# A change to a kernel

A Trainium2 kernel in raw Bass. Each change is traced through the code before it is run; then its result is given, and at the end why.

## The inputs

From the reference program:

~~~python
D_MODEL = 1024
BATCH = 1
SEQ = 512
DEPTH = 2
DEC_BATCH = 8
DEC_SEQ = 4
PAST_LEN = 2048
PAGE_SIZE = 128
N_MIXERS = 2
N_LRU_LAYERS = (DEPTH + 1) // 2
N_SWA_LAYERS = DEPTH // 2
D_RNN = D_MODEL
LRU_BLOCKS = 8
LRU_BLOCK = D_RNN // LRU_BLOCKS
CONV_W = 4
LRU_C = 8.0
N_HEADS = 16
HEAD_DIM = 64
N_KV_HEADS = 2
GROUP = N_HEADS // N_KV_HEADS
WINDOW = 128
BLK = WINDOW
QKV_DIM = (N_HEADS + 2 * N_KV_HEADS) * HEAD_DIM
D_FF = 4 * D_MODEL
ALPHA = (2.0 * DEPTH) ** 0.25
BETA = (8.0 * DEPTH) ** -0.25
LN_EPS = 1e-5
kernel_name = 'hybrid_rglru_swa_sink_decoder_step'
~~~

The reference program's inputs, by name, type and shape:

~~~text
x_prompt: float32 [1, 512, 1024]
x_sample: float32 [8, 4, 1024]
state_lru_h: float32 [1, 8, 1024]
state_lru_conv: float32 [1, 8, 3, 1024]
cache_swa_k: float32 [1, 8, 128, 2, 64]
cache_swa_v: float32 [1, 8, 128, 2, 64]
lru_w_x: float32 [1, 1024, 1024]
lru_b_x: float32 [1, 1024]
lru_w_y: float32 [1, 1024, 1024]
lru_b_y: float32 [1, 1024]
lru_conv_w: float32 [1, 4, 1024]
lru_conv_b: float32 [1, 1024]
lru_w_ga: float32 [1, 8, 128, 128]
lru_b_ga: float32 [1, 8, 128]
lru_w_gi: float32 [1, 8, 128, 128]
lru_b_gi: float32 [1, 8, 128]
lru_lam: float32 [1, 1024]
lru_w_out: float32 [1, 1024, 1024]
lru_b_out: float32 [1, 1024]
swa_w_qkv: float32 [1, 1024, 1280]
swa_b_qkv: float32 [1, 1280]
swa_sinks: float32 [1, 16]
swa_w_o: float32 [1, 1024, 1024]
swa_b_o: float32 [1, 1024]
mlp_w_up: float32 [2, 1024, 4096]
mlp_w_down: float32 [2, 4096, 1024]
ln1_g: float32 [2, 1024]
ln1_b: float32 [2, 1024]
ln2_g: float32 [2, 1024]
ln2_b: float32 [2, 1024]
~~~

## The kernel

This version passes the check below. Parts that the changes do not touch are left out, as marked.

~~~python
import numpy as np
import concourse.bass as bass
from concourse import mybir
from contextlib import ExitStack
F32 = mybir.dt.float32
F32R = mybir.dt.float32r
ALU = mybir.AluOpType
ACT = mybir.ActivationFunctionType
AX = mybir.AxisListType
D = 1024
SEQ, DEC_B, DEC_T = 512, 8, 4
NS = DEC_B * DEC_T
TOK = SEQ + NS
KT = D // 128
# ... lines 15 to 23 left out
HALF = [(0, 256), (256, TOK - 256)]
HW = TOK - 256
# ... lines 26 to 36 left out
def tile_pos(L, h, m):
    return 16 * L + 8 * h + m
TILES = (0, 1, 2, 4, 5, 6, 3, 7, 8, 12, 9, 16, 13, 10, 14, 11, 15)
DEC = TILES.index(16)
# ... lines 41 to 45 left out
BANKS = 8
def build(nc, xp_t, xs_t, vec, w_y, w_x, w_ga, w_gi, w_out, w_qkv, w_o, w_up, w_down,
          ck_t, cache_k, cache_v, y_t, small, k_p, v_p, k_s, v_s):
    ctx = ExitStack()
    with ctx:
        top = [nc.sbuf_base]
        def place(name, shape, dt, at=None):
            size = int(np.prod(shape[1:])) * 4
            if at is None:
                at = (top[0] + 31) // 32 * 32
                top[0] = at + size
            t = nc.alloc_sbuf_tensor_at(name, shape, dt, offset=at)
            t_at[name] = at
            return t
        t_at = {}
# ... lines 61 to 74 left out
        ones = place("ones", [128, 128], F32)
# ... lines 76 to 82 left out
        th_g = place("th_g", [128, 2, HW], F32)
        decay = place("decay", [128, 2, HW], F32)
        u = place("u", [128, 2, 3 + 256], F32)
        us = place("us", [128, 2, DEC_B, 3 + DEC_T], F32)
# ... lines 87 to 92 stand in the diff
        msq = place("msq", [128, HW], F32, t_at["decay"])
        relu = place("relu", [128, 2, HW], F32, t_at["xc_even"])
        h_sq = place("h_sq", [128, 2, HW], F32, t_at["th_g"])
# ... lines 96 to 98 left out
        h22 = place("h22", [128, 2, HW], F32, t_at["decay"])
# ... lines 100 to 132 left out
        bank = ctx.enter_context(nc.psum_tensor("bank", [128, BANKS, 512], F32))
        def sem(name):
            return ctx.enter_context(nc.semaphore(name))
        s_vec = sem("vec_loaded")
        s_xa = [sem(f"x_half_a_loaded_{k}") for k in range(4)]
        s_xb = sem("x_half_b_loaded")
        s_arrived = [sem(f"slab_arrived_{i}") for i in range(STAGES)]
        s_whi, s_wlo = sem("slab_hi_done"), sem("slab_lo_done")
        s_unit = sem("unit_done")
        s_evA, s_evV = sem("read_by_scalar"), sem("read_by_vector")
        s_xhi, s_xlo, s_res0 = sem("x_hi_done"), sem("x_lo_done"), sem("residual_ready")
        s_const = sem("constants_ready")
        s_sp, s_spe = sem("softplus_in"), sem("softplus_exp")
        s_dv = sem("derived_ready")
        s_halo, s_conv = sem("halo_ready"), sem("conv_done")
        s_xchi, s_xclo = sem("xc_hi_done"), sem("xc_lo_done")
        s_root, s_gated = sem("root_ready"), sem("gated_ready")
        s_scan, s_p = sem("scan_done"), sem("product_ready")
# ... lines 151 to 156 stand in the diff
        s_hhi, s_hsq, s_hlo = sem("hidden_hi"), sem("hidden_sq"), sem("hidden_lo")
        s_tsum = sem("weight_sum_ready")
        s_ssum = sem("token_sum_ready")
        s_scaled = sem("residual_scaled")
        s_shi, s_slo = sem("token_sum_hi_done"), sem("token_sum_lo_done")
        s_cache = sem("cache_loaded")
        s_tok = sem("token_major_transposed")
        s_tokc = sem("token_major_copied")
        s_sc, s_sm, s_max = sem("scores_done"), sem("scores_masked"), sem("max_ready")
        s_exp, s_den, s_nrm = sem("exp_done"), sem("denominators_ready"), sem("probs_normed")
        s_pt, s_pt_read = sem("probs_transposed"), sem("probs_t_copied")
        s_pv, s_ohi, s_olo = sem("values_done"), sem("mixed_hi"), sem("mixed_lo")
        s_rows, s_rowsc = sem("decode_rows_done"), sem("decode_rows_copied")
        s_fin, s_finsq, s_finvar = sem("final_sums_done"), sem("final_mean_squared"), sem("final_variance_ready")
        s_finstd, s_diag, s_finroot = sem("final_deviation_ready"), sem("diagonal_ready"), sem("final_root_spread")
        s_yfin = sem("y_out_vector")
        s_out, s_kept, s_kv_kept = sem("trunk_written"), sem("states_written"), sem("new_keys_values_written")
        s_seqA, s_seqV, s_seqP = sem("scalar_order"), sem("vector_order"), sem("pool_order")
        block = ctx.enter_context(nc.Block())
        def psum(l, c, p, t):
            n = chunk_unit(l, c, {P1: 6, P6: 6, P7: 6, P4: 6, P5: 4, P3: 4, P2: 2}[p])
            return bank[:, (n + t) % BANKS, :]
# ... lines 179 to 182 left out
        mark = {}
        special = {}
        def plan(name, who, banks=()):
            mark[name] = len(reader)
# ... lines 187 to 189 left out
        def bank_of(n):
            return special[n] if n in special else n % BANKS
# ... lines 192 to 201 left out
        def plan_tiles(name, L, banks=()):
            plan((name, L, 0), "V" * 8, banks)
            plan((name, L, 1, 0), "V" * ahead(L))
            plan(("ln", L, 0), "AV")
            plan((name, L, 1, 1), "V" * (8 - ahead(L)))
        def plan_mlp(l):
            plan(("ln", 2 * l, 1), "AV")
# ... lines 209 to 211 left out
            plan(("ln", 2 * l + 1, 0), "AV")
            plan(("last_rest", l), "A" * 3 + "V" * 8)
        def chunk_unit(l, c, at):
            if c == 0:
                return mark[("first", l)] + at
            if c < CHUNKS - 1:
                return mark[("loop", l)] + 32 * (c - 1) + at
            return mark[("last", l)] + at if at < 13 else mark[("last_rest", l)] + at - 13
# ... lines 220 to 228 left out
        def unit_of(name, L, h, m):
            if name == "down":
                return down_unit(L // 2, CHUNKS - 1, h, m)
            if h == 0:
                return mark[(name, L, 0)] + m
            return mark[(name, L, 1, 0)] + m if m < ahead(L) else mark[(name, L, 1, 1)] + m - ahead(L)
        plan_tiles("o", 0)
        plan_mlp(0)
        plan(("ln", 1, 1), "AV")
        plan(("qkv", 0, 0), "AAAA")
        plan(("qkv", 1, 0), "AAAA")
        ab = [(mark[("qkv", 0, 0)] + k) % BANKS for k in range(BANKS)]
# ... lines 241 to 245 left out
        plan(("qkv", 2, 1), "AA", FILL[0:2])
        def qkv_unit(g, h, t):
            return mark[("qkv", 1, 1, 2)] + t - 2 if (g, h) == (1, 1) and t >= 2 else mark[("qkv", g, h)] + t
# ... lines 249 to 254 stand in the diff
        uv = [w_up[l].rearrange("(k p) c -> p k c", p=128) for l in range(2)]
        dwv = [w_down[l].rearrange("(k p) c -> p k c", p=128) for l in range(2)]
        def quad(view, g, j):
# ... lines 258 to 284 left out
        def plan_mlp_jobs(l):
# ... lines 286 to 289 left out
            for c in range(1, CHUNKS - 1):
                ring[0] = w0 + 8 * c
                b = [arrive() for _ in range(4)]
                d = [arrive() for _ in range(4)]
# ... lines 294 to 324 left out
        for p in range(4):
            frees(("pair", p), mark[("y", 2 * p + 1)] + 2)
# ... lines 327 to 365 left out
        def _(sp):
# ... lines 367 to 372 left out
            def load(j, src):
                if emptied[j] is not None:
                    sp.wait_ge(s_wlo, emptied[j] + 1)
# ... lines 376 to 382 left out
            def load_down(l, c, i=0):
                for k, emptier in enumerate((T2, T3, T4, B22)):
                    sp.wait_ge(s_wlo, i * SPLITS + (split_no(l, c, emptier) + 1))
# ... lines 386 to 389 left out
            def load_blocks(l, c, i=0, freed=None):
                for b in range(4):
                    sp.wait_ge(s_wlo, i * SPLITS + freed[b])
# ... lines 393 to 423 left out
            for p in range(4):
# ... lines 425 to 432 left out
                sp.wait_ge(s_wlo, emptied[j] + 1)
# ... lines 434 to 478 left out
        def _(act):
# ... lines 480 to 485 left out
            def split(js):
                for j in js:
                    hi, _, raw = split_targets(j)
                    kind, w = jobs[j]
                    act.wait_ge(s_arrived[where[j][0]], where[j][1])
                    if kind == "w" and w >= SLOTS:
                        act.wait_ge(s_unit, free_at[w - SLOTS])
                    if kind == "g" and j >= 14:
                        act.wait_ge(s_unit, mark[("gate", 2 * ((j - 4) // 5) - 3)] + 4)
                    A(hi, raw, ACT.Copy).then_inc(s_whi, 1)
            def split_in(l, c, k, freed, i=0):
                j = split_no(l, c, k)
                hi, _, raw = split_targets(j)
                if k in SUMS:
                    act.wait_ge(s_tsum, i * 4 + (4 * ((CHUNKS - 2) * l + c - 1) + SUMS.index(k) + 1))
                else:
                    act.wait_ge(s_arrived[where[j][0]], i * 32 + where[j][1])
                act.wait_ge(s_unit, i * 32 + freed)
                A(hi, raw, ACT.Copy).then_inc(s_whi, 1)
            def unit(n):
                act.wait_ge(s_unit, n + 1)
# ... lines 507 to 550 left out
            def chain_root(s, last):
                _, n = HALF[s % 2]
                act.wait_ge(s_seqA, last)
                A(th_r[:, :, :n], th_r[:, :, :n], ACT.Sqrt).then_inc(s_root, 1)
            def chain_hi(s):
                p, (c0, n) = s // 2, HALF[s % 2]
                act.wait_ge(s_p, s + 1)
                A(m_hi[:, 2 * p:2 * p + 2, c0:c0 + n], z[:, s % 2, :, :n], ACT.Copy).then_inc(s_phi, 1)
# ... lines 559 to 566 left out
            def gelu(s, t):
                p, (_, n) = s // 2, HALF[s % 2]
                A(z[:, s % 2, t, :n], unit(mark[("y", s)] + t)[:, :n], ACT.Gelu_apprx_tanh,
                  bias=V("b_y", 2 * p + t)).then_inc(s_evA, 1)
            def gelu_in(t):
                A(z[:, 1, t, :], unit(mark[("y", 7)] + t)[:, :HW], ACT.Identity, bias=V("b_y", 6 + t))\
                    .then_inc(s_evA, 1)
            for s in range(8):
                h, (_, n) = s % 2, HALF[s % 2]
# ... lines 576 to 602 left out
                if s >= 1:
                    act.wait_ge(s_unit, mark[("gate", s - 1)] + 4)
                A(xc_hi[:, :, :n], xc[s % 2][:, :, :n], ACT.Copy).then_inc(s_xchi, 1)
# ... lines 606 to 621 left out
            def square(L, h, m):
                c0, n = HALF[h]
                pos = tile_pos(L, h, m)
                act.wait_ge(s_evV, read_by(unit_of("down" if L % 2 else "o", L, h, m) + 1, "V"))
                if pos >= 2:
                    act.wait_ge(s_s2, pos - 1)
# ... lines 628 to 631 left out
            act.wait_ge(s_evA, read_by(mark[("y", 7)] + 2, "A"))
# ... lines 633 to 636 left out
            def norm_stats(L, h):
                _, n = HALF[h]
                m0 = mark[("ln", L, h)]
                idx = 2 * L + h
                if idx:
                    act.wait_ge(s_xhat, 4 * idx)
# ... lines 643 to 648 stand in the diff
                for k in range(KT):
                    act.wait_ge(s_xhat, 4 * idx + k // 2 + 1)
                    g, b = V("ln_g", L * KT + k), V("ln_b", L * KT + k)
# ... lines 652 to 659 left out
            def tiles(L, early, late):
# ... lines 661 to 664 left out
                for m in range(4 if L == 0 else KT, KT):
                    split(early[m:m + 1])
# ... lines 667 to 676 left out
            def up(l, q, c=0, i=0):
# ... lines 678 to 680 left out
                act.wait_ge(s_unit, i * 24 + (n0 + 1))
                act.wait_ge(s_hsq, i * 8 + (t0 + 1))
                A(relu[:, q % 2, :n], bank[:, n0 % BANKS, :n], ACT.Relu).then_inc(s_evA, 1)
                act.wait_ge(s_evA, i * 8 + read_by(n0 + 1, "A"))
                A(m_hi[:, q % 4, c0:c0 + n], relu[:, q % 2, :n], ACT.Square).then_inc(s_hhi, 1)
            def token_sum(l, n, hi, raw):
                act.wait_ge(s_ssum, 4 * l + n)
                A(hi, raw, ACT.Copy).then_inc(s_shi, 1)
            def keep(l, c, i, p, t, dst):
                n0 = chunk_unit(l, c, p + t)
                act.wait_ge(s_unit, i * 32 + (n0 + 1))
                A(dst, psum(l, c, p, t)[:, 0:dst.shape[1]], ACT.Copy).then_inc(s_evA, 1)
            def hidden(l, c, i, n, t, h, ready):
                c0, w = HALF[h]
                act.wait_ge(*ready)
                A(m_hi[:, t:t + 2, c0:c0 + w], (h11, h12, h21, h22)[n][:, :, 0:w], ACT.Copy).then_inc(s_hhi, 2)
            def chunk(l, c, i=0):
# ... lines 698 to 723 left out
                act.wait_ge(s_unit, i * 32 + product_done(l, c, P4))
                b0 = chunk_unit(l, c, 6) % BANKS
# ... lines 726 to 733 left out
            def scale_residual(l, h):
                c0, n = HALF[h]
                if h == 0:
                    act.wait_ge(s_ylo, 8 * 4 * l + 8)
                else:
                    act.wait_ge(s_ssum, 4 * l + 3)
                for t in range(4):
                    a = acc[:, 2 * t:2 * t + 2, c0:c0 + n]
                    A(a, a, ACT.Copy, scale=ALPHA).then_inc(s_scaled, 1)
            def mlp(l):
# ... lines 744 to 770 left out
                split(range(j7, j7 + 4))
                for q in range(4):
                    for k in ((0, 1), (2,), (3,), ())[q]:
                        split([j7 + 4 + k])
# ... lines 775 to 780 stand in the diff
                up(l, 6, CHUNKS - 1)
                gj = job_at[("qkv", 0)][0]
                def beside(t):
                    if t == 1:
# ... lines 785 to 797 left out
            def qkv(g, h, ts=range(4)):
                c0, n = HALF[h]
                for t in ts:
# ... lines 801 to 805 left out
                    else:
                        bq = dv[:, 4, i - 2:i - 1]
                        if h == 1:
                            ordered(A(q_s[:, :, i - 2, :], src[:, 256:n].rearrange("p (b t) -> p b t", t=DEC_T),
                                      ACT.Identity, bias=bq, scale=HD ** -0.5))
# ... lines 811 to 817 stand in the diff
            norm_apply(1, 1, lambda t: qkv(1, 0, [t]))
            def exponentials(o):
                w = step_width(TILES[o])
                act.wait_ge(s_max, o + 1)
# ... lines 822 to 825 left out
            def take_transposes(o):
# ... lines 827 to 829 left out
                ins = A(probs_t[:, o % 2, 0, :], bank[:, TRANS[0], :], ACT.Copy)
                if step_width(TILES[o]) > WIN:
                    ordered(ins)
                    rows = NS if TILES[o] == 16 else 128
                    ins = A(probs_t[0:rows, o % 2, 1, :], bank[0:rows, TRANS[1], :], ACT.Copy)
                ins.then_inc(s_pt_read, 1)
            def take_mixed(o):
                act.wait_ge(s_pv, o + 1)
                dst, src = mixed(o, x_hi)
                A(dst, src, ACT.Copy).then_inc(s_ohi, 1)
# ... lines 840 to 854 left out
            A(v_tok[:, :, :], bank[:, FILL[0], :].rearrange("p (n d) -> p n d", n=NB), ACT.Copy).then_inc(s_tokc, 1)
            act.wait_ge(s_tok, 2)
            A(k_tok[:, :], bank[:, FILL[1], 0:128], ACT.Copy).then_inc(s_tokc, 1)
            A(kv_new[:, :, :], bank[0:NS, FILL[1], 128:384].rearrange("p (n d) -> p n d", n=2), ACT.Copy)\
# ... lines 859 to 862 left out
            for o in range(2, 17):
# ... lines 864 to 872 left out
                if o == DEC:
                    act.wait_ge(s_rows, 1)
                    A(rows16[:, :, :, :], bank[:, PV[o % 2], 0:256].rearrange("p (v b d) -> p v b d", v=2, b=2),
                      ACT.Copy).then_inc(s_rowsc, 1)
# ... lines 877 to 891 left out
        def _(dve):
# ... lines 893 to 898 left out
            def split(js):
                for j in js:
                    hi, lo, raw = split_targets(j)
                    dve.wait_ge(s_whi, j + 1)
                    vt.tensor_tensor(lo, raw, hi.bitcast(F32), ALU.subtract).then_inc(s_wlo, 1)
            def split_in(l, c, k, i=0):
# ... lines 905 to 907 left out
                vt.tensor_tensor(lo, raw, hi.bitcast(F32), ALU.subtract).then_inc(s_wlo, 1)
            def weight_sum(l, c, k, i=0):
# ... lines 910 to 917 left out
                if k != T1:
                    dve.wait_ge(s_tsum, i * 4 + (n + SUMS.index(k)))
                if k == T1 and c > 1:
                    dve.wait_ge(s_wlo, i * SPLITS + (split_no(l, c - 1, T1) + 1))
                if k in (T2, T4):
                    dve.wait_ge(s_wlo, i * SPLITS + (split_no(l, c, B11 if k == T2 else B21) + 1))
                vt.tensor_tensor(dst, a, b, ALU.subtract).then_inc(s_tsum, 1)
            def halves(k):
                return x_hi[:, k:k + 4, 0:256].bitcast(F32), x_lo[:, k:k + 4, 0:256].bitcast(F32)
            def token_sums_12(l):
# ... lines 928 to 934 left out
                vt.tensor_tensor(raw_b[:, :, 0:256], raw_b[:, :, 0:256], lo, ALU.subtract).then_inc(s_ssum, 1)
            def token_sum_3(l, part):
                hi, lo = halves(0)
                if part == 0:
# ... lines 939 to 941 left out
                    vt.tensor_tensor(raw_a[:, :, 0:256], acc[:, 0:4, 256:512], hi, ALU.subtract).then_inc(s_seqV, 1)
                else:
                    dve.wait_ge(s_seqV, seq[0])
                    vt.tensor_tensor(raw_a[:, :, 0:256], raw_a[:, :, 0:256], lo, ALU.subtract).then_inc(s_ssum, 1)
# ... lines 946 to 950 left out
            def token_lo(l, n, lo, hi, raw):
                dve.wait_ge(s_shi, 4 * l + n)
                vt.tensor_tensor(lo, raw, hi.bitcast(F32), ALU.subtract).then_inc(s_slo, 1)
            def unit(n):
                dve.wait_ge(s_unit, n + 1)
                return bank[:, bank_of(n), :]
            def x_split(h, ks=range(4)):
                c0, n = HALF[h]
                for k in ks:
                    dve.wait_ge(s_xhi, 4 * h + k + 1)
                    vt.tensor_tensor(x_lo[:, 2 * k:2 * k + 2, c0:c0 + n], acc[:, 2 * k:2 * k + 2, c0:c0 + n],
                                     x_hi[:, 2 * k:2 * k + 2, c0:c0 + n].bitcast(F32), ALU.subtract).then_inc(s_xlo, 1)
            vt.memset(ones[:, :], 1.0 / D).then_inc(s_const, 1)
# ... lines 964 to 1009 left out
            def gated(s):
                _, n = HALF[s % 2]
                dve.wait_ge(s_evA, read_by(mark[("gate", s)] + 4, "A"))
                vt.scalar_tensor_tensor(th_g[:, :, :n], th_g[:, :, :n], 1.0, xc[s % 2][:, :, :n], ALU.add, ALU.mult)\
                    .then_inc(s_gated, 1)
            def recur(s):
# ... lines 1016 to 1044 left out
                if s < 7:
                    dve.wait_ge(s_evA, read_by(mark[("y", s)] + 2, "A"))
# ... lines 1047 to 1049 left out
            def conv_lo(s):
                n = HALF[s % 2][1]
                dve.wait_ge(s_xchi, s + 1)
                if s:
                    dve.wait_ge(s_unit, mark[("gate", s - 1)] + 4)
                vt.tensor_tensor(xc_lo[:, :, :n], xc[s % 2][:, :, :n], xc_hi[:, :, :n].bitcast(F32), ALU.subtract)\
                    .then_inc(s_xclo, 1)
            def product_lo(s):
                p, (c0, n) = s // 2, HALF[s % 2]
                dve.wait_ge(s_phi, s + 1)
                vt.tensor_tensor(m_lo[:, 2 * p:2 * p + 2, c0:c0 + n], z[:, s % 2, :, :n],
                                 m_hi[:, 2 * p:2 * p + 2, c0:c0 + n].bitcast(F32), ALU.subtract).then_inc(s_plo, 1)
# ... lines 1062 to 1065 left out
            for s in range(8):
# ... lines 1067 to 1073 left out
                dve.wait_ge(s_evA, read_by(mark[("x", s)] + 2, "A"))
# ... lines 1075 to 1126 left out
            def tile_done(L, h, m, src, n_read):
# ... lines 1128 to 1132 left out
                pos = tile_pos(L, h, m)
# ... lines 1134 to 1136 left out
                if pos:
                    dve.wait_ge(s_s1, pos)
                s1 = sums[h][0]
                if m == 0:
                    vt.tensor_copy(s1[:, :n], acc[:, m, c0:c0 + n]).then_inc(s_s1, 1)
                else:
                    vt.tensor_tensor(s1[:, :n], acc[:, m, c0:c0 + n], s1[:, :n], ALU.add).then_inc(s_s1, 1)
            def norm_stats(L, h):
                _, n = HALF[h]
                m0 = mark[("ln", L, h)]
                idx = 2 * L + h
                dve.wait_ge(s_evA, read_by(m0 + 1, "A"))
                ordered(vt.tensor_tensor(msq[:, :n], mean[:, :n], mean[:, :n], ALU.mult))
# ... lines 1150 to 1155 stand in the diff
                idx = 2 * L + h
                def pair(a, t):
                    return a[:, 2 * t:2 * t + 2, c0:c0 + n]
                def wide(a):
                    return a[:, 0:n].rearrange("p (o n) -> p o n", o=1).broadcast_to([128, 2, n])
                def low(t):
# ... lines 1162 to 1164 left out
                    vt.tensor_tensor(pair(x_lo, t), pair(acc, t), pair(x_hi, t).bitcast(F32), ALU.subtract)\
                        .then_inc(s_ylo, 2)
                for t in range(4):
                    seq[0] += 1
                    vt.tensor_tensor(pair(acc, t), pair(acc, t), wide(mean), ALU.subtract).then_inc(s_seqV, 1)
# ... lines 1170 to 1182 left out
            def tiles(name, L, early, late):
# ... lines 1184 to 1187 left out
                for m in range(4 if L == 0 else KT, KT):
                    add_tile(name, L, 0, m)
                    if m % 2:
                        split(early[m // 2:m // 2 + 1])
# ... lines 1192 to 1198 left out
            def up(l, q, c=0, i=0):
# ... lines 1200 to 1208 left out
                vt.tensor_tensor(m_lo[:, q % 4, c0:c0 + n], h_sq[:, q % 2, :n],
                                 m_hi[:, q % 4, c0:c0 + n].bitcast(F32), ALU.subtract).then_inc(s_hlo, 1)
            def accumulate(l, c, h, m, i=0):
# ... lines 1212 to 1214 left out
                dve.wait_ge(s_unit, i * 32 + (n0 + 1))
# ... lines 1216 to 1218 left out
                vt.tensor_tensor(a, bank[:, n0 % BANKS, :n], a, ALU.add).then_inc(s_evV, 1)
            def accumulate_pair(l, h, m):
                c0, n = HALF[h]
                n0 = down_unit(l, 0, h, m)
                b0 = n0 % BANKS
                a = acc[:, m:m + 2, c0:c0 + n]
                dve.wait_ge(s_unit, n0 + 2)
                dve.wait_ge(s_scaled, 8 * l + 4 * h + m // 2 + 1)
                vt.tensor_tensor(a, bank[:, b0:b0 + 2, :n], a, ALU.add).then_inc(s_evV, 2)
            def combine(l, c, i, at, p, kept, kept_at):
                n0 = chunk_unit(l, c, at)
                dve.wait_ge(s_unit, i * 32 + (n0 + 1))
# ... lines 1231 to 1239 left out
            def hidden_lo(l, c, i, n, t, h):
                c0, w = HALF[h]
                dve.wait_ge(s_hhi, i * 8 + ((CHUNKS * l + c) * 8 + 2 * n + 2))
                vt.tensor_tensor(m_lo[:, t:t + 2, c0:c0 + w], (h11, h12, h21, h22)[n][:, :, 0:w],
                                 m_hi[:, t:t + 2, c0:c0 + w].bitcast(F32), ALU.subtract).then_inc(s_hlo, 2)
# ... lines 1245 to 1295 left out
            def mlp(l):
# ... lines 1297 to 1307 left out
                def sums(t):
                    if t < 3:
                        accumulate_pair(l, 0, 2 * t + 2)
                norm_apply(2 * l, 1, sums, first_sums,
# ... lines 1312 to 1347 left out
                    accumulate(l, CHUNKS - 2, 1, m)
                for q in range(4):
                    for k in ((0, 1), (2,), (3,), ())[q]:
                        split([j7 + 4 + k])
# ... lines 1352 to 1357 stand in the diff
                def ups(t):
                    if t == 0:
                        up(l, 6, CHUNKS - 1)
                def tail(t):
# ... lines 1362 to 1366 left out
                        add_tile("down", L, 1, 2 * t - 2)
                        add_tile("down", L, 1, 2 * t - 1)
                norm_apply(L, 0, tail, ups,
# ... lines 1370 to 1375 stand in the diff
            split([o1])
            dve.wait_ge(s_res0, 2 * KT)
            add_tile("o", 0, 0, 0)
# ... lines 1379 to 1381 left out
            add_tile("o", 0, 0, 3)
            gated(7)
            recur(7)
# ... lines 1385 to 1390 stand in the diff
            def mask_max(o):
                T = TILES[o]
                w = step_width(T)
# ... lines 1394 to 1422 left out
            def mixed_lo(o):
                dve.wait_ge(s_ohi, o + 1)
                dst, src = mixed(o, x_lo)
                hi, _ = mixed(o, x_hi)
                vt.tensor_tensor(dst, src, hi.bitcast(F32), ALU.subtract).then_inc(s_olo, 1)
# ... lines 1428 to 1448 left out
            dve.wait_ge(s_wlo, job_at[("o", 1, 0)][0] + 8)
# ... lines 1450 to 1455 left out
            def centre(t):
                dve.wait_ge(s_sqt, tile_pos(3, 1, 2 * t + 1) + 1)
                seq[0] += 1
                vt.tensor_tensor(columns(t), columns(t), spread(mean_bank), ALU.subtract).then_inc(s_seqV, 1)
# ... lines 1460 to 1485 left out
        def _(pool):
# ... lines 1487 to 1496 left out
            def low_product(s):
                p, (c0, n) = s // 2, HALF[s % 2]
                pool.wait_ge(s_phi, s + 1)
                pt.tensor_tensor(m_lo[:, 2 * p:2 * p + 2, c0:c0 + n], z[:, s % 2, :, :n],
                                 m_hi[:, 2 * p:2 * p + 2, c0:c0 + n].bitcast(F32), ALU.subtract).then_inc(s_plo, 1)
# ... lines 1502 to 1506 left out
            def add_square(L, h, m):
                _, n = HALF[h]
# ... lines 1509 to 1512 left out
                if pos:
                    pool.wait_ge(s_s2, pos)
                if m == 0:
                    pt.tensor_copy(s2[:, :n], squares[:, pos % 2, :n]).then_inc(s_s2, 1)
                else:
                    pt.tensor_tensor(s2[:, :n], squares[:, pos % 2, :n], s2[:, :n], ALU.add).then_inc(s_s2, 1)
            def residual(L, h):
                c0, n = HALF[h]
                idx = 2 * L + h
                for k in range(KT):
                    a = acc[:, k, c0:c0 + n]
                    if L == 1:
                        pool.wait_ge(s_ylo, 8 * 3 + (k + 1 if h else 2))
# ... lines 1526 to 1553 left out
            pool.wait_ge(s_unit, down_unit(0, CHUNKS - 2, 0, 7) + 1)
# ... lines 1555 to 1566 left out
            def slab_lo(j):
                hi, lo, raw = split_targets(j)
                pool.wait_ge(s_whi, j + 1)
                pool.wait_ge(s_wlo, j)
                pt.tensor_tensor(lo, raw, hi.bitcast(F32), ALU.subtract).then_inc(s_wlo, 1)
# ... lines 1572 to 1589 left out
        def _(pe):
            mm = nc.tensor.matmul
            def free_bank(n):
                if n >= BANKS:
                    prev = used_before(n)
                    who = reader[prev]
                    pe.wait_ge(s_evA if who == "A" else s_evV, read_by(prev + 1, who))
            def product(n, width, pieces, gate={}):
                out = bank[:, bank_of(n), :width]
                last = len(pieces) - 1
                for k, (wh, wl, xh, xl) in enumerate(pieces):
                    if k in gate:
                        pe.wait_ge(*gate[k])
                    mm(out, wh, xh, start=(k == 0), stop=False)
                    mm(out, wh, xl, start=False, stop=False)
                    ins = mm(out, wl, xh, start=False, stop=(k == last))
                ins.then_inc(s_unit, 1)
# ... lines 1607 to 1612 left out
            def pair_unit(n, w0, t, h):
                free_bank(n)
# ... lines 1615 to 1620 left out
            def gates(s):
                p, h = s // 2, s % 2
                n = HALF[h][1]
                pe.wait_ge(s_wlo, job_at[("gates", p)][0] + 1)
                pe.wait_ge(s_xclo, s + 1)
                for t in range(2):
                    for g in range(2):
                        n0 = mark[("gate", s)] + 2 * t + g
                        free_bank(n0)
                        off = 256 * t + 128 * g
                        product(n0, n, [(gate_hi[:, p % 2, off:off + 128], gate_lo[:, p % 2, off:off + 128],
                                         xc_hi[:, t, :n], xc_lo[:, t, :n])])
# ... lines 1633 to 1638 stand in the diff
                pe.wait_ge(s_s2, tile_pos(L, h, 7) + 1)
                free_bank(n0 + 1)
                mm(bank[:, (n0 + 1) % BANKS, :n], ones[:, :], sums[h][1][:, :n], start=True, stop=True)\
                    .then_inc(s_unit, 1)
            def group_by_k(ns, h, pieces_of, ready, middle=None):
                width = HALF[h][1]
                for n in ns:
                    free_bank(n)
                for k in range(KT):
                    for on in ready(k):
                        pe.wait_ge(*on)
                    for t, n in enumerate(ns):
                        wh, wl, xh, xl = pieces_of(t)[k]
                        out = bank[:, n % BANKS, :width]
                        mm(out, wh, xh, start=(k == 0), stop=False)
                        mm(out, wh, xl, start=False, stop=False)
                        ins = mm(out, wl, xh, start=False, stop=(k == KT - 1))
                        if k == KT - 1:
                            ins.then_inc(s_unit, 1)
                    if k == 2 and middle:
                        middle()
            def group_by_half(n0, h, pieces_of, ready, middle=None, early=3):
                width = HALF[h][1]
                for t in range(4):
                    free_bank(n0 + t)
                def step(t, k):
                    wh, wl, xh, xl = pieces_of(t)[k]
                    out = bank[:, bank_of(n0 + t), :width]
                    mm(out, wh, xh, start=(k == 0), stop=False)
                    mm(out, wh, xl, start=False, stop=False)
                    ins = mm(out, wl, xh, start=False, stop=(k == KT - 1))
                    if k == KT - 1:
                        ins.then_inc(s_unit, 1)
                for k in range(4):
# ... lines 1673 to 1676 left out
                    if middle and k == early:
                        middle()
                for t in range(4):
                    for k in range(4, KT):
                        if t == 0:
# ... lines 1682 to 1687 stand in the diff
            for s in range(8):
                p, h = s // 2, s % 2
                j, w0 = job_at[("pair", p)]
                if s == 0:
# ... lines 1692 to 1694 left out
                    group_by_k(range(2), 0, pieces0,
                               lambda k: ((s_xlo, k // 2 + 1), (s_wlo, k // 4 + 1)))
                else:
                    if s == 1:
                        pe.wait_ge(s_xlo, 8)
                    pe.wait_ge(s_wlo, j + 2)
                    for t in range(2):
                        pair_unit(mark[("x", s)] + t, w0, t, h)
                if s:
                    gates(s - 1)
                pe.wait_ge(s_wlo, j + 4)
                for t in range(2):
                    pair_unit(mark[("y", s)] + t, w0 + 2, t, h)
            def one_step(n0, t, k, h, pieces_of):
                wh, wl, xh, xl = pieces_of(t)[k]
                out = bank[:, (n0 + t) % BANKS, :HALF[h][1]]
                mm(out, wh, xh, start=(k == 0), stop=False)
                mm(out, wh, xl, start=False, stop=False)
                ins = mm(out, wl, xh, start=False, stop=(k == KT - 1))
                if k == KT - 1:
                    ins.then_inc(s_unit, 1)
            def two_tiles(n0, pieces_of):
                for t in range(2):
                    free_bank(n0 + t)
# ... lines 1719 to 1724 left out
            def first_tiles(n0, j, pieces_of):
                def step(t, k):
                    one_step(n0, t, k, 0, pieces_of)
                for pair in ((0, 1), (2, 3)):
                    for t in pair:
                        free_bank(n0 + t)
                    for k in range(KT - 2):
                        pe.wait_ge(s_wlo, j + 1 + k // 2)
# ... lines 1733 to 1736 left out
                pe.wait_ge(s_wlo, j + 4)
# ... lines 1738 to 1741 left out
            def late_tile(m):
                j, w0 = job_at[("o", 1, m // 4)]
                n0 = unit_of("o", 2, 0, m)
                pe.wait_ge(s_wlo, j + 4)
                pe.wait_ge(s_olo, 8)
                free_bank(n0)
                product(n0, HALF[0][1], quad_pieces(w0, m % 4, 0))
            def project(l):
                L = 2 * l
                src = (m_hi, m_lo) if l == 0 else (x_hi, x_lo)
                for h in range(l, 2):
                    for m in range(KT):
                        j, w0 = job_at[("o", l, m // 4)]
                        if l == 0 and h == 0:
# ... lines 1756 to 1758 left out
                            if m == 4:
                                group_by_half(n0, 0, lambda t: quad_pieces(w0, t, 0, *src),
                                              lambda k: ((s_wlo, j + 1 + k // 2),))
# ... lines 1762 to 1776 left out
            def down(l, c, h, w0, i=0):
# ... lines 1778 to 1781 left out
                for k in range(4):
                    pe.wait_ge(s_hlo, i * 8 + (t0 + k + 1))
                    if h == 0 and 0 < c < CHUNKS - 1:
                        pe.wait_ge(s_wlo, i * SPLITS + (split_no(l, c, DOWN[k]) + 1))
                    elif h == 0:
                        pe.wait_ge(s_wlo, slabs_of(l, c) + 5 + k)
                    for m in range(4):
# ... lines 1789 to 1793 left out
                        if k == 3:
                            ins.then_inc(s_unit, 1)
# ... lines 1796 to 1798 left out
            def up(l, c, h, w0, ts=range(4)):
                if h == 0:
                    pe.wait_ge(s_wlo, slabs_of(l, c) + 4)
# ... lines 1802 to 1805 left out
            def winograd(l, c, p, t, w0, i, k_w, width, xs, fresh, free):
# ... lines 1807 to 1816 left out
                ins.then_inc(s_unit, 3 if (p, t) == (P4, 1) else 1)
            def chunk_up(l, c, w0, i=0):
# ... lines 1819 to 1829 left out
                def weights(k_w):
                    pe.wait_ge(s_wlo, i * SPLITS + (split_no(l, c, k_w) + 1))
# ... lines 1832 to 1897 left out
            def scores(o):
# ... lines 1899 to 1904 left out
                if T < 16:
# ... lines 1906 to 1908 left out
                    for v in range(2):
                        for e in range(2):
                            ins = mm(bank[:, b0 + v, 256 * e:256 * e + w],
                                     q_tile(2 * (T % 4) + e)[HD * v:HD * v + HD, WIN * n:WIN * n + WIN],
                                     k_t[HD * v:HD * v + HD, lo:lo + w], start=True, stop=True)
                else:
                    pe.wait_ge(s_cache, 32)
                    for v in range(2):
                        for bq in range(2):
                            for j in range(4):
# ... lines 1919 to 1921 left out
                                mm(out[:, 0:WIN], qs, kc_t[HD * v:HD * v + HD, b, :], start=True, stop=True)
                                ins = mm(out[:, WIN:WIN + NS], qs, k_t[HD * v:HD * v + HD, SEQ:TOK],
# ... lines 1924 to 1936 left out
            def values(o):
# ... lines 1938 to 1945 left out
                for v in range(2):
# ... lines 1947 to 1949 left out
                    for kb, blk in enumerate(blocks):
                        ins = mm(out, v_tok[:, blk, HD * v:HD * v + HD],
# ... lines 1952 to 1954 left out
            def decode_rows():
# ... lines 1956 to 1958 left out
                for v in range(2):
                    for bq in range(2):
                        at = 256 * v + 128 * bq
                        out = bank[:, PV[o % 2], 64 * (2 * v + bq):64 * (2 * v + bq) + HD]
                        mm(out, probs_t[0:NS, o % 2, 1, at:at + 128], kv_new[:, 1, HD * v:HD * v + HD],
                           start=True, stop=False)
                        for j in range(4):
                            ins = mm(out[32 * j:32 * j + 32, :], probs_t[:, o % 2, 0, at + 32 * j:at + 32 * j + 32],
                                     vc[:, 4 * bq + j, HD * v:HD * v + HD], start=False, stop=True)
                ins.then_inc(s_rows, 1)
            def decode_columns():
                pe.wait_ge(s_rowsc, 1)
                for v in range(2):
                    for bq in range(2):
                        ins = mm(bank[HD * v:HD * v + HD, PV[DEC % 2], 128 * bq:128 * bq + 128],
                                 rows16[:, v, bq, :], ident, start=True, stop=True)
# ... lines 1975 to 1984 stand in the diff
                if g == 2:
                    pe.wait_ge(s_wlo, j + 2)
                    pair_unit(n0, w0, t, h)
                    return
# ... lines 1989 to 1995 stand in the diff
            qkv(1, 1, 0)
            scores(2)
            qkv(1, 1, 1)
# ... lines 1999 to 2033 left out
            mean_of, squares_of = sums[1]
            pe.wait_ge(s_s1, tile_pos(3, 1, 6) + 1)
            mm(bank[:, mean_bank, 0:HW], ones[:, :], mean_of[:, :], start=True, stop=False)
            pe.wait_ge(s_evV, read_by(unit_of("down", 3, 1, 7) + 1, "V"))
            mm(bank[:, mean_bank, 0:HW], ones[:, :], acc[:, KT - 1, 256:TOK], start=False, stop=True).then_inc(s_fin, 1)
            for b in range(3):
                out = bank[0:96, column_bank, b:b + 1]
                mm(out, mean_of[:, 96 * b:96 * b + 96], ones[:, 0:1], start=True, stop=False)
                ins = mm(out, acc[:, KT - 1, 256 + 96 * b:352 + 96 * b], ones[:, 0:1], start=False, stop=True)
            ins.then_inc(s_fin, 1)
            last = tile_pos(3, 1, 7)
            pe.wait_ge(s_s2, last)
            pe.wait_ge(s_sqt, last + 1)
            for b in range(3):
                out = bank[0:96, square_bank, b:b + 1]
                mm(out, squares_of[:, 96 * b:96 * b + 96], ones[:, 0:1], start=True, stop=False)
                ins = mm(out, sqt[:, last % 2, 96 * b:96 * b + 96], ones[:, 0:1], start=False, stop=True)
            ins.then_inc(s_fin, 1)
            pe.wait_ge(s_diag, 1)
            for b in range(3):
                ins = mm(bank[:, root_bank, 96 * b:96 * b + 96], ones[0:96, :], diag[:, b, :], start=True, stop=True)
# ... lines 2055 to 2125 left out
~~~

## The check

Each version is built for the chip and then run in the instruction-level simulator with its race detector on. The run must end, and the outputs must be finite and agree with the reference within bounds. A version can fail by a data race, a semaphore race, a deadlock, NaN or inf, wrong values, a read of memory that it has not written, or a refusal by the build. The simulator fills memory that was never written with NaN and refuses most reads of bytes that still belong to an earlier tile.

## Change 1, to the kernel above

~~~diff
--- before.py
+++ after.py
@@ -87,6 +87,9 @@
         sums = [[place("sum_a", [128, HW], F32, t_at["z"]), place("sumsq_a", [128, HW], F32, t_at["z"] + 4 * HW)],
                 [place("sum_b", [128, HW], F32), place("sumsq_b", [128, HW], F32)]]
         sqt = place("sqt", [128, 2, HW], F32, t_at["sq"])
+        red_lo = place("red_lo", [128, 2, HW], F32R)
+        red_hi = place("red_hi", [128, 2, HW], F32R, t_at["u"])
+        ones_r = place("ones_r", [128, 128], F32R, t_at["decay"] + 4 * HW)
         xc = [xc_at, place("xc_odd", [128, 2, HW], F32, t_at["sum_b"])]
         mean = place("mean", [128, HW], F32, t_at["th_r"])
         rstd = place("rstd", [128, HW], F32, t_at["th_r"] + 4 * HW)
@@ -151,6 +154,7 @@
         s_phi, s_plo = sem("product_hi_done"), sem("product_lo_done")
         s_gelu = sem("last_gelu_done")
         s_sqt, s_s1, s_s2 = sem("square_ready"), sem("sum_added"), sem("square_added")
+        s_redhi, s_redlo, s_ones = sem("sum_hi_done"), sem("sum_lo_done"), sem("ones_rounded")
         s_var, s_std = sem("variance_ready"), sem("deviation_ready")
         s_xhat, s_y, s_ylo, s_res = sem("normed"), sem("y_ready"), sem("y_lo_done"), sem("residual_done")
         s_yout = [sem("y_out_even"), sem("y_out_odd")]
@@ -249,6 +253,9 @@
         plan_tiles("o", 2, [FILL[m % 2] for m in range(KT)])
         plan_mlp(1)
         mean_bank, column_bank, square_bank, root_bank = (bank_of(unit_of("down", 3, 1, m)) for m in range(4))
+        SPLIT_SUMS = ((1, 0), (1, 1), (3, 0))
+        def sum_no(L, h, part):
+            return 2 * SPLIT_SUMS.index((L, h)) + part
         def read_by(n, who):
             return sum(1 for r in reader[:n] if r == who)
         yv, xv, ov, qv, pv = (w.rearrange("(k p) c -> p k c", p=128) for w in (w_y, w_x, w_out, w_qkv, w_o))
@@ -643,6 +650,14 @@
                 A(mean[:, :n], unit(m0)[:, :n], ACT.Copy).then_inc(s_evA, 1)
                 act.wait_ge(s_var, idx + 1)
                 A(rstd[:, :n], msq[:, :n], ACT.Sqrt).then_inc(s_std, 1)
+            def sum_hi(L, h, part):
+                _, n = HALF[h]
+                no = sum_no(L, h, part)
+                act.wait_ge((s_s1, s_s2)[part], tile_pos(L, h, 7) + 1)
+                if no >= 2:
+                    act.wait_ge(s_unit, mark[("ln", *SPLIT_SUMS[no // 2 - 1])] + part + 1)
+                    act.wait_ge(s_redlo, no - 1)
+                A(red_hi[:, part, :n], sums[h][part][:, :n], ACT.Copy).then_inc(s_redhi, 1)
             def norm_apply(L, h, beside=lambda t: None):
                 c0, n = HALF[h]
                 idx = 2 * L + h
@@ -775,6 +790,8 @@
                     up(l, q, CHUNKS - 1)
                 for m in range(KT):
                     square(L, 0, m)
+                sum_hi(L, 0, 0)
+                sum_hi(L, 0, 1)
                 up(l, 4, CHUNKS - 1)
                 norm_stats(L, 0)
                 up(l, 5, CHUNKS - 1)
@@ -811,7 +828,9 @@
                         A(q_tile(i - 2)[:, c0:c0 + 256], src[:, 0:256], ACT.Identity, bias=bq, scale=HD ** -0.5)\
                             .then_inc(s_evA, 1)
             qj = [job_at[("qkv", g)][0] for g in range(3)]
+            sum_hi(1, 1, 0)
             split([qj[1]])
+            sum_hi(1, 1, 1)
             norm_stats(1, 1)
             split(range(qj[1] + 1, qj[1] + 4))
             qkv(0, 0)
@@ -1150,6 +1169,14 @@
                 vt.tensor_tensor(msq[:, :n], unit(m0 + 1)[:, :n], msq[:, :n], ALU.subtract).then_inc(s_evV, 1)
                 dve.wait_ge(s_evV, read_by(m0 + 2, "V"))
                 vt.tensor_scalar(msq[:, :n], msq[:, :n], 0.0, EPS, ALU.max, ALU.add).then_inc(s_var, 1)
+            def sum_lo(L, h, part):
+                _, n = HALF[h]
+                no = sum_no(L, h, part)
+                dve.wait_ge(s_redhi, no + 1)
+                if no >= 2:
+                    dve.wait_ge(s_unit, mark[("ln", *SPLIT_SUMS[no // 2 - 1])] + part + 1)
+                vt.tensor_tensor(red_lo[:, part, :n], sums[h][part][:, :n], red_hi[:, part, :n].bitcast(F32),
+                                 ALU.subtract).then_inc(s_redlo, 1)
             def norm_apply(L, h, after_low=lambda t: None, after_mult=lambda t: None, after_centre=lambda: None,
                            after_root=lambda: None):
                 c0, n = HALF[h]
@@ -1352,6 +1379,9 @@
                     up(l, q, CHUNKS - 1)
                 for m in range(KT):
                     add_tile("down", L, 0, m)
+                vt.tensor_copy(ones_r[:, :], ones[:, :]).then_inc(s_ones, 1)
+                sum_lo(L, 0, 0)
+                sum_lo(L, 0, 1)
                 up(l, 4, CHUNKS - 1)
                 norm_stats(L, 0)
                 gj = job_at[("qkv", 0)][0]
@@ -1370,6 +1400,8 @@
                            after_centre=lambda: up(l, 5, CHUNKS - 1))
                 for m in range(4, KT):
                     add_tile("down", L, 1, m)
+                    if l == 0 and m == KT - 1:
+                        sum_lo(L, 1, 0)
                     if l == 0 and m > 4:
                         split([gj + m - 4])
             o1 = job_at[("o", 0, 1)][0]
@@ -1385,6 +1417,7 @@
             tiles("o", 0, (), next_slabs(("mlp", 0)))
             mlp(0)
             qj = job_at[("qkv", 1)][0]
+            sum_lo(1, 1, 1)
             split([qj])
             norm_stats(1, 1)
             norm_apply(1, 1, after_centre=lambda: split([qj + 1, qj + 2]), after_root=lambda: split([qj + 3]))
@@ -1633,6 +1666,15 @@
             def norm_sums(L, h):
                 _, n = HALF[h]
                 n0 = mark[("ln", L, h)]
+                if (L, h) in SPLIT_SUMS:
+                    pe.wait_ge(s_ones, 1 + L // 2)
+                    for part in range(2):
+                        pe.wait_ge(s_redlo, sum_no(L, h, part) + 1)
+                        free_bank(n0 + part)
+                        out = bank[:, (n0 + part) % BANKS, :n]
+                        mm(out, ones_r[:, :], red_hi[:, part, :n], start=True, stop=False)
+                        mm(out, ones_r[:, :], red_lo[:, part, :n], start=False, stop=True).then_inc(s_unit, 1)
+                    return
                 pe.wait_ge(s_s1, tile_pos(L, h, 7) + 1)
                 free_bank(n0)
                 mm(bank[:, n0 % BANKS, :n], ones[:, :], sums[h][0][:, :n], start=True, stop=True).then_inc(s_unit, 1)
@@ -1682,6 +1724,8 @@
                             for on in ready(k):
                                 pe.wait_ge(*on)
                         step(t, k)
+                        if middle and t == 0 and k == early:
+                            middle()
             pe.wait_ge(s_const, 1)
             for _ in range(WARM):
                 mm(bank[:, BANKS - 1, 0:128], ones[:, :], ones[:, :], start=True, stop=True)
@@ -1975,10 +2019,10 @@
                 ins.then_inc(s_pv, 1)
             project(0)
             mlp(0)
-            def qkv_group(g, h, middle=None):
+            def qkv_group(g, h, middle=None, early=3):
                 j, w0 = job_at[("qkv", g)]
                 group_by_half(qkv_unit(g, h, 0), h, lambda t: quad_pieces(w0, t, h),
-                              lambda k: ((s_wlo, j + k // 2 + 1), (s_ylo, 8 * (2 + h) + k + 1)), middle)
+                              lambda k: ((s_wlo, j + k // 2 + 1), (s_ylo, 8 * (2 + h) + k + 1)), middle, early)
             def qkv(g, h, t):
                 j, w0 = job_at[("qkv", g)]
                 n0 = qkv_unit(g, h, t)
@@ -1989,7 +2033,7 @@
                 free_bank(n0)
                 product(n0, HALF[h][1], quad_pieces(w0, t, h))
             ident = V("ident", 0, 128)
-            qkv_group(0, 0, lambda: norm_sums(1, 1))
+            qkv_group(0, 0, lambda: norm_sums(1, 1), 6)
             qkv_group(1, 0)
             qkv_group(0, 1, lambda: scores(0))
             scores(1)
~~~

### Trace

1. Hunks in order.
   - Placement adds `red_lo` (new space, 2·288·4 = 2304 B), `red_hi` over `u`, and `ones_r` at `decay`+1152.
   - New semaphores are `s_redhi`, `s_redlo`, `s_ones`. `SPLIT_SUMS` numbers (1,0), (1,1), (3,0) as 0/1, 2/3, 4/5.
   - ACT gains `sum_hi`, called before `up(l, 4)` and around `split([qj[1]])`.
   - DVE gains `sum_lo` and the `ones_r` copy, in `mlp` and before `split([qj])`.
   - PE `norm_sums` gets a two-matmul branch into the same two `ln` banks.
   - `group_by_half` can call `middle` in its second loop, and `qkv_group(0, 0)` passes `early` 6.

2. Do the aliases fit? HW = 544-256 = 288.
   - `u` is 2·259·4 = 2072 B. `us` starts at 2080 past it and is 2·8·7·4 = 448 B, so the pair reaches 2528. `red_hi` needs 2304 and stays inside.
   - `decay` is 2304 B. `msq` takes 0..1151 and `ones_r` 1152..1663, so `msq` and `ones_r` are disjoint.
   - `xc_odd` lies over `sum_b` and `sumsq_b`, and `red_lo` is placed after both, so that layout does not move.
   - The total SBUF use cannot be formed from the printed lines; growth is 2304 B.

3. `h22` also lies over `decay`. Can it destroy `ones_r`, or be destroyed? `h22` belongs to the looped chunks; the printed last-chunk steps use `relu` and `h_sq`, at `xc_even` and `th_g`. The copy comes after the h=0 `add_tile` calls, past the loop. ACT reads `h22` in `hidden` and increments `s_hhi`; DVE `hidden_lo` waits for that before its own read, so the copy is behind ACT's read. `mlp(1)` overwrites `ones_r` with `h22`, then the copy is repeated. PE waits `s_ones` at 1 + L//2: 1 for L=1 and 2 for L=3. The PE reads for (1,0) and (1,1) finish before their units, which DVE `norm_stats` awaited before `mlp(1)`. This alias is ordered.

4. Who last used `u` and `us` before the first `sum_hi`, which has no reuse wait because `no` is 0? `h21` of the looped chunks, which lies over `u`, did, and ACT has since waited on units and tile counts downstream of it. If a state-output DMA reads those bytes directly, its ordering stands in left-out lines. The same holds for any cache buffer placed there. Nothing printed shows a conflict.

5. Counts for (1,0). ACT `sum_hi(1,0,0)` waits `s_s1` ≥ 16+7+1 = 24; DVE has issued all eight h=0 `add_tile`s before its first `sum_lo`. Part 1 waits `s_s2` ≥ 24, from Pool, fed by the squares that ACT issued just before. DVE `sum_lo` waits `s_redhi` 1 and 2, then PE waits `s_redlo` 1 and 2. Could Pool need `up(l, 4)` before its square 7? PE and `norm_stats` needed that count already, but `up(4)` used to stand ahead of that wait on ACT. Pool's middle lines are left out; the printed `up` code shows no Pool input.

6. Data visibility on one engine. DVE reads the sum it just wrote: the path is `s_s1` to ACT to `s_redhi` to DVE, a semaphore path, which the Trainium skill's VectorE page names as a cure for a stale same-engine read after write. For the squares the path is Pool, `s_s2`, ACT, DVE. PE waits only `s_redlo`, which implies `s_redhi`, so `red_hi` is visible too.

7. Counts for (1,1). `sum_hi(1,1,0)`, number 2, waits `s_s1` ≥ 24+7+1 = 32, `s_unit` ≥ mark(ln,1,0)+1, and `s_redlo` ≥ 1. That covers both readers of `red_hi` part 0. Part 1 waits unit +2 and `s_redlo` ≥ 2. DVE waits `s_redhi` 3 and 4 plus the same units, covering `red_lo`. For (3,0), `s_s1` needs 48+7+1 = 56, `s_redlo` 3 and 4, and the units of ln(1,1). DVE's own order is (1,0), (1,1), (3,0), equal to ACT's. Each semaphore has one incrementing engine.

8. Deadlock at (1,1)? DVE's order is `add_tile` 7, `sum_lo(1,1,0)`, `split([gj+3])`, `sum_lo(1,1,1)`, `split([qj])`. ACT's is the end of `mlp(0)`, `sum_hi(1,1,0)`, hi split of `qj[1]`, `sum_hi(1,1,1)`.
   - ACT's square 7 needs only `add_tile` 7. The DVE splits gj+1 and gj+2 come before the new wait, so the staging of gj+3 is not held by it unless left-out lines reach further.
   - ACT's `qj[1]` split may need the lo split of gj+3 for its staging slot. DVE does that after `s_redhi` 3, which ACT has given earlier. No cycle.
   - Its slot wait `free_at[w - SLOTS]`: a chunk holds eight slabs, so a ring of at least eight puts the old tenant in the last MLP chunk, whose units precede ln(1,1).

9. PE with `early` 6. The first loop runs k = 0..3, so `middle` is not called there. In the second, t=0: k=4, 5, 6, then `middle`, then k=7. At k=6 PE needs `s_wlo` = gj+4, given by DVE `split([gj+3])`, which needs nothing from this PE group. Then it needs `s_redlo` 3 and 4, and step 8 delivers them. Unit order: the plan places ("ln",1,1) before ("qkv",0,0). `middle` adds its two units before k=7 adds the first qkv unit, so each `s_unit` threshold keeps its meaning. Without `middle`, or with `early` 3, the second call does not fire, so there is no double call.

10. PSUM. The open qkv groups hold four banks and the `ln` units the two preceding numbers modulo 8, so they are distinct. The Trainium skill's PSUM page clears written bits per bank × quadrant at a starting matmul; here each bank has its own start, then one accumulating matmul. `free_bank` precedes each start. The unit increment rides on the second matmul, and matmuls complete in order.

11. Reuse of `sums`. Their later writers, in left-out waits, were ordered behind PE's old read. The new readers ACT and DVE finish before PE's unit, so a wait on that unit still covers them. Whether it is that unit is not printed.

12. Legality and values. PE operands are float32r on both sides, written by ACT and DVE with F32R outputs. Widths are 256 or 288, under 512. 1/1024 is a power of two, exact when rounded. Hi plus lo keeps nearly the full sum. The DVE subtract reads `red_hi` bitcast to F32, with all operands in SBUF on 128 partitions.

13. Weighing. No fault follows from the printed lines. The riskiest new access is ACT's write of `red_hi` over `u`. Its reuse after the earlier reads of `red_hi` is closed by `act.wait_ge(s_redlo, no - 1)` with the unit wait, and its first use by the chain since the last looped chunk's use of `h21`. What remains open is a hidden tenant of `u` or a state DMA, then the space total. The forecast is that it passes.

Verdict before the run: it passes the check (chance of passing: 82 in 100).

### Result

The version passed the check. It also gave the right result on a Trainium2 chip.

## Why change 1 passed

A near version failed with a data race:

~~~text
PsumBankConflict: PSUM bank conflict (core 0): Activation READ(bank) and the earlier PE WRITE(bank) both use PSUM bank 6, partitions 0-31, and nothing orders them: the earlier instruction is PE instruction #4259 and engine Activation is only synchronized with PE instructions through #4257.
Prior Instruction I-9065 :  PE Matmult out=[dt.float32@bank_set+3072:[[4096, 128], [1, 288]]] in=[dt.float32r@red_lo_79_set:[[576, 128], [1, 288]], dt.float32r@ones_r_81_set:[[128, 128], [1, 128]]] start_tensor_calc=False stop_tensor_calc=True tile_size=(128, 128) tile_position=(0, 0)  update:S[unit_done]++1
[cut]
~~~

From that version to this one:

~~~diff
--- before.py
+++ after.py
@@ -1725,6 +1725,6 @@
                                 pe.wait_ge(*on)
                         step(t, k)
-                    if middle and early == KT + t:
-                        middle()
+                        if middle and t == 0 and k == early:
+                            middle()
             pe.wait_ge(s_const, 1)
             for _ in range(WARM):
@@ -2034,5 +2034,5 @@
                 product(n0, HALF[h][1], quad_pieces(w0, t, h))
             ident = V("ident", 0, 128)
-            qkv_group(0, 0, lambda: norm_sums(1, 1), KT)
+            qkv_group(0, 0, lambda: norm_sums(1, 1), 6)
             qkv_group(1, 0)
             qkv_group(0, 1, lambda: scores(0))
~~~

The easiest place to break is where `norm_sums(1, 1)` runs inside the open qkv group. `s_unit` is one running count: a reader of unit n waits for n + 1, so PE must finish units in planned order. The code plans `("ln", 1, 1)` before `("qkv", 0, 0)`. Here `if middle and t == 0 and k == early:` with 6 issues both sums before step k = 7 of t = 0, the first qkv step that does `ins.then_inc(s_unit, 1)`.

The near version tested `early == KT + t` after the inner k loop, with `early` = `KT`. The sums then followed the finished t = 0 column. Its increment raised `s_unit` to m0 + 1, m0 being `mark[("ln", 1, 1)]`, and satisfied a wait meant for the mean.

The message fits. The PE write is the `red_lo` matmul, without a part offset, so part 0, into bank 6 (3072 / 512), with `update:S[unit_done]++1`. ACT is synchronized only through #4257, two instructions before #4259. The ACT read is likely `A(mean[:, :n], unit(m0)[:, :n], ACT.Copy)`, and #4257 likely the last matmul of qkv t = 0; the message prints neither. The count rule comes from the code. The bank rule is in the message and in the Trainium skill's PSUM page, which reports a hardware error for such overlap.

The trace in hindsight. The forecast was right. Step 9 decided it: `middle` adds its two units "before k=7 adds the first qkv unit", so every threshold keeps its meaning. That is exactly what the near version broke, although step 13 ranked the write over `u` as riskier. Recounted: the counts hold, but step 8 is too narrow in saying that ACT's square 7 "needs only `add_tile` 7": `square` also does `act.wait_ge(s_s2, pos - 1)`, here 30, so it needs Pool's earlier squares too. The run shows that this wait closes no cycle. Steps 4 and 11 leaned on left-out waits, step 5 on Pool's left-out lines, and step 8 on an assumed ring of at least eight slots. The pass settles for the simulator the doubts about space, a tenant of `u`, the reuse of `sums` and a cycle around the `qj[1]` split. The chip run adds a right result, not proof of each ordering.

To carry over. When work is inserted into an open matmul group and consumers wait on one running completion count, check that every inserted increment comes before the group's first increment if the plan numbers it first.
